# Transformer layer: two feed-forward passes, sparse attention and a gated recurrence

A Trainium2 kernel in Tile, and a series of changes to it. Each change is traced through the code, then its result is given.

`Weights` streams all weights as pieces of up to 1024 columns: the sync queue loads them, the scalar engine writes the high F32R part, the vector engine writes the remainder, and `unit` hands both parts to the products in the order in which they are called. Some chunks of 2048 columns are multiplied with a seven-product scheme whose four forms `p1q3`, `p2`, `q5p7` and `q4p6` share one raw tile. Partial sums accumulate in PSUM tiles of one bank each, four of tag `mm` and four of tag `bp`. Background generators advance one step whenever `unit` moves to a new piece. Tile adds the semaphores and hands out slots, while the tensor, sync and GpSimd queues keep the order of the code.

## The inputs

The reference program's inputs, by name, type and shape:

~~~text
x: float32 [1, 256, 2048]
positions: int32 [1, 256]
ffn1_w_in: float32 [1, 2048, 11264]
ffn1_w_out: float32 [1, 5632, 2048]
ln1_g: float32 [1, 2048]
ln1_b: float32 [1, 2048]
w_in: float32 [1, 2048, 13392]
conv_w: float32 [1, 4, 2560]
conv_b: float32 [1, 2560]
lru_wa: float32 [1, 16, 160, 160]
lru_ba: float32 [1, 2560]
lru_wx: float32 [1, 16, 160, 160]
lru_bx: float32 [1, 2560]
lru_lambda: float32 [1, 2560]
w_attn_branch: float32 [1, 2048, 2048]
w_rnn_branch: float32 [1, 2560, 2048]
w_out: float32 [1, 2048, 2048]
ln2_g: float32 [1, 2048]
ln2_b: float32 [1, 2048]
ffn2_w_in: float32 [1, 2048, 11264]
ffn2_w_out: float32 [1, 5632, 2048]
ln3_g: float32 [1, 2048]
ln3_b: float32 [1, 2048]
~~~

## The kernel

This version passes the check below. Parts that the changes do not touch are left out, as marked.

~~~python
from collections import deque
from contextlib import ExitStack, nullcontext
import concourse.bass as bass
import concourse.tile as tile
from concourse import mybir
from concourse._compat import with_exitstack
F32 = mybir.dt.float32
F32R = mybir.dt.float32r
I32 = mybir.dt.int32
AF = mybir.ActivationFunctionType
OP = mybir.AluOpType
AX = mybir.AxisListType.X
P = 128
S = 256
D = 2048
FF = 5632
NK = D // P
NKF = FF // P
NBK = NKF // 2
SEGS = ((0, 2), (2, 6), (6, 10), (10, 14), (14, 18), (18, 22))
NH = 16
NKV = 4
NIH = 16
RNN = 2560
NR = RNN // P
EPS = 1e-5
ALPHA = 2.0 ** 0.25
THETA = 500000.0
TOPK = 64
NEG = -1e30
TAKEN = -3e38
ATT_SCALE = 128.0 ** -0.5
WI_SCALE = 16.0 ** -0.5 * 64.0 ** -0.5
LRU_C = 8.0
GRP = 4
TPG = NR // GRP
COLS = {}
_n = 0
for _k, _w in (("ln1_g", NK), ("ln1_b", NK), ("ln2_g", NK), ("ln2_b", NK), ("conv_w", 4 * NR),
               ("conv_b", NR), ("ba", NR), ("bx", NR), ("lam", NR)):
    COLS[_k] = (_n, _w)
    _n += _w
NCOLS = _n
LAG = 2
U_BUFS = 53
Z_BUFS = 1
T_BUFS = 8
RAW_BUFS = 5
RAWF_BUFS = 3
WS_BUFS = 1
HL_BUFS = 5
AHEAD = 4
LOADS = 6
FORMS = ("p1q3", "p2", "q5p7", "q4p6")
PIECE = 1024
THREE = (1, 2, 3)
BANKS = {"c": (0, 1), "p1q3": (2, 0), "p2": (0,), "q5p7": (3,), "q4p6": (1, 2)}
FAST_A = (2, 3)
ONE_A = (3,)
def block_plan(chunks, fills, lead=2, n=4, late=True):
    plain = [("c", k) for q in range(n) if q not in chunks for k in (4 * q, 4 * q + 2)]
    forms = [(f, q) for q in chunks for f in FORMS]
    rest = ["o"] * fills
    plan = [(rest.pop(), 0) for _ in range(min(lead, fills))] + plain[:1]
    plain = plain[1:]
    slow = []
    while plain or rest:
        for which in (plain, rest) if late else (rest, plain):
            if which:
                p = which.pop(0)
                slow.append((p, 0) if p == "o" else p)
    if not forms:
        return plan + slow
    step = len(forms) / (len(slow) + 1)
    n = 0
    for i, f in enumerate(forms):
        plan.append(f)
        while len(slow) > n and i + 1 >= (n + 1) * step:
            plan.append(slow[n])
            n += 1
    return plan
def layer_plans(third=(1, 3)):
    plans = [block_plan((), 0)] * 2
    plans += [block_plan(third, 2, 0)] + [block_plan(THREE if n == 4 else (1, 3), 2, 0) for n in (3, 4, 5)]
    plans += [block_plan(THREE, 4, 3)] * (NBK - 6)
    return plans
FILLS = [(g, nb, 2 * p) for g, (b0, b1) in enumerate(SEGS[:-1]) for nb in range(4) for p in range(b1 - b0)]
PLANS = layer_plans()
PLANS2 = layer_plans()
A_ORDER = (6, 7, None, 4, 5, 0, 1, 2, 3)
A_FAST = {b: () if b == 6 else ONE_A if b in (5, 1) else FAST_A for b in range(8)}
GATE_FAST = ((), (), (), (3,), FAST_A, FAST_A, (), ())
YA_FAST = ((), (0, 1), (0, 1), (0, 1))
YR_FAST = ((0, 1), (0, 1), (0,), (0,))
MG_FAST = ((), (0, 1), (0,))
YA_FORMS = (0, 1)
YR_FORMS = (0, 1)
MG_FORMS = (0, 1)
LAG_MG = (7, 3)
assert all(sum(f == "o" for p in q for f, _ in p) == len(FILLS) for q in (PLANS, PLANS2))
OUT_LAST = ([(nb, k) for nb in (0, 1) for k in (0, 2, 4)] + [(nb, 6) for nb in (0, 1)]
            + [(nb, k) for nb in (2, 3) for k in (0, 2, 4, 6)])
LAG_T = (7, 6)
LAG_LN = 4
WIDE = (4, 3, 2)
WARM = 10
LAG_ROPE = 5
def pairs(w):
    return w.rearrange("p (h q) -> p q h", h=2)
class Weights:
    def __init__(self, nc, pool, pieces, on_piece):
        self.nc, self.pool, self.on_piece = nc, pool, on_piece
        self.fast_pool = None
        self.wide = None
        self.wides = set()
        self.pieces = pieces
        self.raw = {}
        self.sums = {}
        self.hl = {}
        self.loaded = 0
        self.split = 0
        self.cur = -1
        self.limit = None
        self.off = 0
    def key(self, i):
        ap, form = self.pieces[i]
        return id(ap) if form else i
    def size(self, i):
        ap, form = self.pieces[i]
        return ap.shape[1] if not form else 512 if form == "p2" else PIECE
    def load_to(self, i, between=None):
        nc = self.nc
        while self.loaded <= min(i, len(self.pieces) - 1):
            ap, form = self.pieces[self.loaded]
            k = self.key(self.loaded)
            if k not in self.raw:
                n = ap.shape[1]
                if form:
                    t = self.fast_pool.tile([P, 2 * PIECE], F32, name=f"rf{self.loaded}", tag="rf", bufs=RAWF_BUFS)
                else:
                    t = self.pool.tile([P, PIECE], F32, name=f"raw{self.loaded}", tag="raw", bufs=RAW_BUFS)
                self.raw[k] = t
                if between:
                    between(self.loaded)
                if self.loaded:
                    nc.sync.dma_start(t[:, :n], ap)
                else:
                    nc.sync.dma_start(t[:, :n // 2], ap[:, :n // 2])
                    nc.sync.dma_start(t[:, n // 2:n], ap[:, n // 2:])
            self.loaded += 1
    def prefetch(self, n):
        nc = self.nc
        done = self.loaded
        for i in range(self.loaded, len(self.pieces)):
            ap, form = self.pieces[i]
            if form and self.key(i) not in self.raw:
                self.loaded, n = i, n - 1
                self.load_to(i)
                if not n:
                    break
        self.loaded = done
    def operand(self, k, form):
        v = self.nc.vector
        b = self.raw[k].rearrange("p (r j c) -> p j r c", r=4, j=4)
        if form == "p1q3":
            t = self.fast_pool.tile([P, PIECE], F32, name=f"ws{self.split}", tag="ws", bufs=WS_BUFS)
            t = self.sums[k] = t.rearrange("p (f r c) -> p f r c", f=2, r=4)
            v.tensor_tensor(t, b[:, 0:4:3], b[:, 1:2].to_broadcast([P, 2, 4, P]), op=OP.add)
            return b[:, 0:4:3]
        t = self.sums[k]
        if form == "p2":
            v.tensor_tensor(b[:, 1], t[:, 1], b[:, 0], op=OP.add)
            return b[:, 2:3]
        if form == "q5p7":
            v.tensor_tensor(b[:, 0], b[:, 1], b[:, 2], op=OP.add)
            return t
        del self.sums[k]
        return b[:, 0:2]
    def split_to(self, i, step=PIECE):
        nc = self.nc
        while self.split <= min(i, len(self.pieces) - 1):
            form = self.pieces[self.split][1]
            self.load_to(self.split)
            k = self.key(self.split)
            if self.split in self.wides:
                h, l = ([self.wide() for _ in range(2)] for _ in range(2))
                for c in range(2):
                    src = self.raw[k][:, c * 512:(c + 1) * 512]
                    nc.scalar.activation(h[c], src, AF.Copy)
                    nc.vector.tensor_tensor(l[c], src, h[c], op=OP.subtract)
                self.hl[self.split] = (h, l)
                del self.raw[k]
                self.split += 1
                continue
            h, l = (self.pool.tile([P, PIECE], F32R, name=f"w{s}{self.split}", tag=f"w{s}", bufs=HL_BUFS)
                    for s in "hl")
            n = self.size(self.split)
            if form:
                parts = [(self.operand(k, form), *(x[:, :n].rearrange("p (f r c) -> p f r c", r=4, c=P)
                                                   for x in (h, l)))]
            else:
                parts = [tuple(x[:, q:min(n, q + step)] for x in (self.raw[k], h, l)) for q in range(0, n, step)]
            for src, hp, lp in parts:
                self.last_h = nc.scalar.activation(hp, src, AF.Copy)
                self.last = nc.vector.tensor_tensor(lp, src, hp, op=OP.subtract)
            self.hl[self.split] = (h, l)
            if form in (None, FORMS[-1]):
                del self.raw[k]
            self.split += 1
    def unit(self, n):
        if self.cur < 0 or self.off == self.size(self.cur):
            self.hl.pop(self.cur, None)
            self.cur += 1
            self.off = 0
            self.load_to(self.cur + AHEAD + LOADS)
            self.split_to(self.limit or self.cur + AHEAD)
            self.on_piece()
        h, l = self.hl[self.cur]
        o = self.off
        self.off += n
        assert self.off <= self.size(self.cur)
        if self.cur in self.wides:
            return pairs(h[o // 512]), pairs(l[o // 512])
        if n == P:
            return h[:, o:o + n], l[:, o:o + n]
        if n == 512:
            return pairs(h[:, o:o + n]), pairs(l[:, o:o + n])
        f, r = divmod(o // S, 2)
        return tuple(v[:, f * 512:(f + 1) * 512].rearrange("p (h r c) -> p r c h", h=2, r=2)[:, r] for v in (h, l))
class Background:
    def __init__(self):
        self.lanes = {}
    def add(self, lane, gen, width=1):
        self.lanes.setdefault(lane, [deque(), [], width])[0].append(gen)
    def step(self):
        for lane in list(self.lanes):
            queue, active, width = self.lanes[lane]
            for g in list(active):
                if next(g, StopIteration) is StopIteration:
                    active.remove(g)
            if len(active) < width and queue:
                g = queue.popleft()
                if next(g, StopIteration) is not StopIteration:
                    active.append(g)
    def busy(self, lane):
        return lane in self.lanes and bool(self.lanes[lane][0] or self.lanes[lane][1])
    def drain(self, *lanes):
        while any(self.busy(l) for l in lanes):
            self.step()
class Lazy:
    def __init__(self, n, per, make, ahead=1, early=0):
        self.n, self.per, self.make, self.ahead, self.early = n, per, make, ahead, early
        self.tiles = []
        self.made = 0
        self.halves = None
    def __len__(self):
        return self.n
    def __getitem__(self, k):
        while self.made < min(self.n // self.per, (k + self.early) // self.per + 1 + self.ahead):
            self.tiles += self.make(self.made)
            self.made += 1
        return self.tiles[k]
@with_exitstack
def tile_layer(ctx, tc, x_fm, x_tm, pos, f1a, f1o, wA, wki, wB, wG, lru, wab, wrb, wo, f2a, f2o,
               cols_d, ln1_g, ln1_b, ln2_g, ln2_b, ln3_g, ln3_b, out):
    nc = tc.nc
    pool = ctx.enter_context(tc.tile_pool(name="sb", bufs=1))
    spill = ctx.enter_context(tc.tile_pool(name="dr", bufs=1, space=bass.MemoryType.DRAM))
    psum = ctx.enter_context(tc.tile_pool(name="ps", bufs=1, space=bass.MemoryType.PSUM))
    ctx.enter_context(tc.manual_schedule(engines={mybir.EngineType.PE, mybir.EngineType.SP, mybir.EngineType.Pool}))
    V, A, T, G = nc.vector, nc.scalar, nc.tensor, nc.gpsimd
    count = [0]
    def name(s):
        count[0] += 1
        return f"{s}{count[0]}"
    def U(s="u", dt=F32):
        return pool.tile([P, 512], dt, name=name(s), tag="u", bufs=U_BUFS)
    def UHL(s):
        return U(s, F32R).rearrange("p (a t) -> p a t", a=2)
    def T1(s="t"):
        return temps.tile([P, S], F32, name=name(s), tag="t", bufs=T_BUFS)
    def SM(n, s="s", dt=F32):
        return pool.tile([P, 32], dt, name=name(s), tag="sm", bufs=21)[:, :n]
    def C(shape, s, dt=F32):
        return pool.tile(shape, dt, name=s)
    def MM():
        return psum.tile([P, 512], F32, name=name("mm"), tag="mm", bufs=4)
    def BP():
        return psum.tile([P, 512], F32, name=name("bp"), tag="bp", bufs=4)
    bg = Background()
    pieces = []
    def plain(aps):
        for ap in aps:
            for o in range(0, ap.shape[1], PIECE):
                pieces.append((ap[:, o:min(ap.shape[1], o + PIECE)], None))
    def block_pieces(ap, plan, fills=None, fo=None):
        chunk = {}
        for f, k in plan:
# ... lines 299 to 304 left out
            else:
                if k not in chunk:
                    chunk[k] = ap[:, k * 2048:(k + 1) * 2048]
                pieces.append((chunk[k], f))
    def ffn_pieces(fa, fo, plans):
        fills = iter(FILLS)
        for n, plan in enumerate(plans):
            block_pieces(fa[n], plan, fills, fo)
        for nb, k in OUT_LAST:
            k += 2 * SEGS[-1][0]
            plain([fo[nb][:, k * 512:k * 512 + PIECE]])
    wides = set()
    def wide(n):
        wides.update(range(len(pieces) - n, len(pieces)))
# ... lines 319 to 327 left out
    RX, RG = 0, NR
# ... lines 329 to 340 left out
    for b in range(6, 8):
        block_pieces(wG[b], block_plan(GATE_FAST[b], 0, 0))
    for b in range(4):
        block_pieces(wrb[b], block_plan(YR_FAST[b], 0, 0, NR // 4))
    for nb in range(3):
        block_pieces(wo[nb], block_plan(MG_FAST[nb], 0, 0))
    plain([wo[3]])
    wide(WIDE[1])
    ffn_pieces(f2a, f2o, PLANS2)
    wide(WIDE[2])
    W = Weights(nc, pool, pieces, bg.step)
    W.wide = lambda: U("wd", F32R)
    W.wides = wides
    W.fast_pool = ctx.enter_context(tc.tile_pool(name="f1", bufs=1))
    temps = ctx.enter_context(tc.tile_pool(name="t", bufs=1))
    xraw = [U("x") for _ in range(NK // 2)]
    def warm_up():
        raw, t = U("wu"), U("wu", F32R)
        V.memset(raw, 1.0)
        V.tensor_copy(t, raw)
        for _ in range(WARM):
            ps = BP()
            T.matmul(ps, t[:, :P], t, start=True, stop=True)
    warm_up()
    def load_x_fm(k2):
        nc.sync.dma_start(xraw[k2], x_fm[:, k2 * 512:(k2 + 1) * 512])
    def split_x(k2):
        r = []
        for c in range(2):
            src = xraw[k2][:, c * S:(c + 1) * S]
            hl = UHL("xs")
            A.activation(hl[:, 0], src, AF.Copy)
            V.tensor_tensor(hl[:, 1], src, hl[:, 0], op=OP.subtract)
            r.append(hl)
        return r
# ... lines 376 to 390 left out
    G.memset(mhalf, -0.5)
    def col(k, i):
        o, w = COLS[k]
        return cols[:, o + i:o + i + 1]
# ... lines 395 to 402 left out
    def first_consts():
        V.tensor_scalar(ident, jp, 0.0, None, op0=OP.is_equal)
        yield
# ... lines 406 to 482 left out
    with tc.manual_schedule():
        for k2 in range(4):
            xs += split_x(k2)
            W.split_to(k2, (256, 512, PIECE, PIECE)[k2])
        for k2 in range(4, NK // 2):
            xs += split_x(k2)
    def later(gen, ins):
        while True:
            with tc.issue_after(ins):
                if next(gen, StopIteration) is StopIteration:
                    return
            yield
    def left(src, forms, k):
        s = U("sf")
        a = [v.rearrange("p (t c) -> p t c", t=2) for v in src]
        q = s.rearrange("p (f c) -> p f c", f=4)
        V.tensor_tensor(q[:, 0], a[0][:, 1], a[1][:, 1], op=OP.subtract)
        V.tensor_tensor(q[:, 2], a[0][:, 0], a[0][:, 1], op=OP.subtract)
        V.tensor_tensor(q[:, 1], q[:, 0], a[0][:, 0], op=OP.subtract)
        V.tensor_tensor(q[:, 3], a[1][:, 0], q[:, 1], op=OP.add)
        h, l = U("sh", F32R), U("sl", F32R)
        A.activation(h, s, AF.Copy)
        V.tensor_tensor(l, s, h, op=OP.subtract)
        forms[k] = h, l
    def left_x(forms):
        for q in THREE:
            for k in (2 * q, 2 * q + 1):
                left((xraw[k][:, :S], xraw[k][:, S:]), forms, k)
                yield
    def left_later(src, forms, k):
        yield
        left(src, forms, k)
    def left_again(x, forms, chunks, lag=0):
        for _ in range(lag):
            yield
        for k in (2 * q + r for q in chunks for r in range(2)):
            f = [T1(), T1()]
            for c in range(2):
                V.tensor_tensor(f[c], x[2 * k + c][:, 0], x[2 * k + c][:, 1], op=OP.add)
            if not lag:
                yield
            left(f, forms, k)
            yield
    xf = {}
# ... lines 527 to 529 left out
    Y = [[None] * 4 for _ in range(2)]
# ... lines 531 to 543 left out
    def row(v, nb, s):
        t = U(s)
        G.dma_start(t, bass.AP(tensor=v.tensor, offset=v.offset + nb * 512, ap=[[0, P], [1, 512]]))
        return t
    def residual(g, b, away=None):
        for nb in range(4):
# ... lines 550 to 555 left out
            for t in range(2):
# ... lines 557 to 560 left out
                yield
    def mmB(ps, x, w, first, last):
        T.matmul(ps, w[0], x.rearrange("p a t -> p (a t)"), start=first, stop=False)
        T.matmul(ps[:, :S], w[1], x[:, 0], start=False, stop=last)
    def blockB(x):
        ps = BP()
        for k in range(len(x)):
            mmB(ps, x[k], W.unit(P), k == 0, k == len(x) - 1)
        return ps
    def three(ps, xh, xl, w, start, stop):
        ps = ps.rearrange("p (q h) -> p q h", h=2)
        T.matmul(ps, xh, w[0], start=start, stop=False)
        T.matmul(ps, xh, w[1], start=False, stop=False)
        T.matmul(ps, xl, w[0], start=False, stop=stop)
    def halves_of(x, t):
        return x[:, 0, t * P:(t + 1) * P], x[:, 1, t * P:(t + 1) * P]
    def tokens(ps, x, t, w, start, stop):
        three(ps, *halves_of(x, t), w, start, stop)
    def together(ops):
        ops = [(ps.rearrange("p (q h) -> p q h", h=2), *rest) for ps, *rest in ops]
        for ps, xh, xl, w, start, stop in ops:
            T.matmul(ps, xh, w[0], start=start, stop=False)
            T.matmul(ps, xl, w[0], start=False, stop=False)
        for ps, xh, xl, w, start, stop in ops:
            T.matmul(ps, xh, w[1], start=False, stop=stop)
# ... lines 586 to 600 left out
    def blockF(x, forms, plan, fill):
        c = e = None
        first, last = {}, {}
        for i, (f, k) in enumerate(plan):
            for b in BANKS.get(f, ()):
                first.setdefault(b, i)
                last[b] = i
        skip = 0
        if getattr(x, "halves", None):
            c = [MM(), MM()]
            eager(x, c)
            skip = 4
        for i, (form, k) in enumerate(plan):
            if i < skip:
                continue
            if form == "o":
                fill()
                continue
            if not c:
                c = [MM(), MM()]
            start, stop = ([f.get(b) == i for b in range(4)] for f in (first, last))
            if form == "c":
                together([(c[t], *halves_of(x[j], t), w, start[t] and j == k, stop[t] and j > k)
                          for j, w in ((j, W.unit(512)) for j in (k, k + 1)) for t in range(2)])
                continue
            if not e:
                e = [BP(), BP()]
            c11, c12, c21 = c[0][:, :S], c[0][:, S:], c[1][:, :S]
            p1, p6, p7, q5 = e[0][:, :S], e[0][:, S:], e[1][:, :S], e[1][:, S:]
            fs = [forms[2 * k + r] for r in range(2)]
            def xop(i, t):
                return [tuple(x[4 * k + 2 * r + i][:, a, t * P:(t + 1) * P] for a in range(2)) for r in range(2)]
            def sop(i):
                return [tuple(v[:, i * P:(i + 1) * P] for v in fs[r]) for r in range(2)]
            def run(ps, ops, start, stop):
                return [(ps, *ops[r], W.unit(S), start and r == 0, stop and r == 1) for r in range(2)]
            if form == "p1q3":
                together(run(p1, xop(0, 0), start[2], stop[2]) + run(c12, sop(3), start[0], stop[0]))
            elif form == "p2":
                together(run(c11, xop(1, 0), start[0], stop[0]))
            elif form == "q5p7":
                together(run(q5, sop(0), start[3], False) + run(p7, sop(2), False, stop[3]))
            else:
                together(run(c21, xop(1, 1), start[1], stop[1]) + run(p6, sop(1), start[2], stop[2]))
        return c, e
    def blockA(x, finish=None, lag=0, ln=None):
        ps = [MM(), MM()]
        n = len(x)
        def half(t, k, w):
            tokens(ps[t], x[k], t, w, k == 0, k == n - 1)
        k = 0
        if getattr(x, "halves", None):
            eager(x, ps)
            k = 8
        lead = 2 * lag
        ranges = [(k, k + 2) for k in range(k, n, 2)]
        if finish:
            ranges = ranges[:-lag] + [(n - lead, n)]
        for k0, k1 in ranges:
            ws = []
            for k in range(k0, k1):
                ws.append(W.unit(512))
                half(0, k, ws[-1])
            if finish and k1 == n:
                finish(ps)
            for k in range(k0, k1):
                if ln and k == n - (1 if n == 8 else 2):
                    ln.half(0)
                half(1, k, ws[k - k0])
        return ps
    def sumB(ps):
        t = T1()
        A.activation(t, ps[:, S:], AF.Copy)
        s = T1()
        V.tensor_tensor(s, ps[:, :S], t, op=OP.add)
        return s
    def split(dst, f):
        A.activation(dst[:, 0], f, AF.Copy)
        V.tensor_tensor(dst[:, 1], f, dst[:, 0], op=OP.subtract)
    stats = {}
    def new_stats(widths=(24, 24)):
        stats["st"] = [SM(30, "st")[:, :n] for n in widths]
    def y_add(ps, nb, t):
        y = Y[t][nb]
        V.scalar_tensor_tensor(y, ps[t], 0.5, y, op0=OP.mult, op1=OP.add)
        V.bn_stats(stats["st"][t][:, nb * 6:nb * 6 + 6], y)
# ... lines 687 to 701 left out
    class InnerNorm(Norm):
        def __init__(self, gk, bk, fast, after):
            self.gk, self.bk, self.fast, self.after = gk, bk, fast, after
            self.hs = Lazy(NK, 4, self.block, 1, 2)
            self.forms = {}
            self.hs.halves = self
        def half(self, t):
            with tc.high_priority():
                self.emit(t)
# ... lines 711 to 735 left out
        def norm(self, nb, t):
            y = Y[t][nb]
            V.tensor_scalar(y, y, self.mv[t], self.r[t], op0=OP.subtract, op1=OP.mult)
        def scaled(self, f, src, k, by_v):
            if by_v:
                V.tensor_scalar(f, src, col(self.gk, k), col(self.bk, k), op0=OP.mult, op1=OP.add)
            else:
                A.activation(f, src, AF.Identity, scale=col(self.gk, k), bias=col(self.bk, k))
        def out(self, k, hl, f, src):
            self.scaled(f, src, k, k % 2)
            split(hl, f)
# ... lines 747 to 769 left out
    class OuterNorm(Norm):
        last = True
        def __init__(self, g, b):
            self.g, self.b, self.rows = g, b, []
        def load(self):
            for v in (self.g, self.b):
                t = W.fast_pool.tile([P, D], F32, name=name("row"), tag="rf", bufs=RAWF_BUFS)
                G.tensor_copy(t[:, :1], stats["st"][1][:, 6:7])
                for o in range(0, D, PIECE):
                    G.dma_start(t[:, o:o + PIECE], bass.AP(tensor=v.tensor, offset=v.offset + o, ap=[[0, P], [1, PIECE]]))
                self.rows.append([t[:, nb * 512:(nb + 1) * 512] for nb in range(4)])
            A.activation(SM(1), stats["st"][1][:, 6:7], AF.Sqrt)
        def finish(self):
# ... lines 783 to 785 left out
            for nb, o, w in ((0, 0, 512), (1, 0, S), (1, S, S)):
                ps = sums[nb, o] = BP()[:, :w]
                T.matmul(ps, ident, self.rows[1][nb][:, o:o + w], start=True, stop=False)
            def first(t, nb):
                y = Y[t][nb]
                V.scalar_tensor_tensor(y, y, self.mv[t], self.rows[0][nb], op0=OP.subtract, op1=OP.mult)
            def second(t, nb, o=0, w=512):
                y = Y[t][nb][:, o:o + w]
                V.scalar_tensor_tensor(y, y, self.r[t], self.rows[1][nb][:, o:o + w], op0=OP.mult, op1=OP.add)
                leave(t, nb, o, w)
            def leave(t, nb, o=0, w=512):
                nc.sync.dma_start(out[t * P:(t + 1) * P, nb * 512 + o:nb * 512 + o + w], Y[t][nb][:, o:o + w])
# ... lines 798 to 803 left out
            def by_pe(nb, o=0, w=512):
                ps, y = sums[nb, o], Y[1][nb][:, o:o + w]
                T.matmul(ps, diag, y, start=False, stop=True)
                A.activation(y, ps, AF.Copy)
# ... lines 808 to 819 left out
    def last_blocks(x, done):
        n = len(x)
        def stats_of(*a):
            with tc.high_priority():
                done(*a)
# ... lines 825 to 842 left out
        for h in range(2):
# ... lines 844 to 847 left out
            with tc.high_priority():
                V.scalar_tensor_tensor(y, d[1 + h][:, :S], 0.5, y, op0=OP.mult, op1=OP.add)
                V.bn_stats(stats["st"][1][:, 18 + 6 * h:24 + 6 * h], y)
    def out_product(x, ln, forms=None, pair=False):
        def done(nb, ps, t):
            y_add(ps, nb, t)
            if nb == 3:
                ln.chain(t)
        def end(ps, t):
            with tc.high_priority():
                done(3, ps, t)
# ... lines 859 to 886 left out
    def ffn(x, forms, ln, plans):
        def gate(c, e, g, i, lag, plain):
            z = W.fast_pool.tile([P, 4 * S], F32, name=name("z"), tag="z", bufs=Z_BUFS)
# ... lines 890 to 918 left out
        g = [[None] * (2 * (b1 - b0)) for b0, b1 in SEGS]
        first = g[0]
        fills = iter(FILLS)
        open_ps = []
        def fill():
            s, nb, k0 = next(fills)
            if k0 == 0:
                open_ps[:] = MM(), MM()
            together([(open_ps[t], *halves_of(g[s][k], t), w, k == 0, k == len(g[s]) - 1)
                      for k, w in ((k, W.unit(512)) for k in (k0, k0 + 1)) for t in range(2)])
            if k0 + 2 == len(g[s]):
                for t in range(2):
                    u = W.fast_pool.tile([P, 512], F32, name=name("yd"), tag="yd", bufs=2)
                    A.activation(u, open_ps[t], AF.Copy, scale=0.5)
                    G.dma_start(Y[t][nb], u, accum_op=OP.add)
        for s, (b0, b1) in enumerate(SEGS):
            for n in range(b0, b1):
                if 2 < n < 6:
                    MM(), MM()
                c, e = blockF(x, forms, plans[n], fill)
                task = gate(c, e, g[s], 2 * (n - b0), LAG_T[n == NBK - 1], ("c", 0) in plans[n])
                with tc.high_priority():
                    next(task)
                bg.add("gate", task)
        new_stats((24, 30) if ln.last else (24, 24))
        out_product(g[-1], ln, pair=True)
    away = [[spill.tile([P, 512], F32, name=name("ys")) for _ in range(4)] for _ in range(2)]
    def put_away():
        for nb in range(4):
            for t in range(2):
                yield
                G.dma_start(away[t][nb], Y[t][nb])
    ln = InnerNorm("ln1_g", "ln1_b", FAST_A, lambda: bg.add("y", put_away()))
    ffn(xs, xf, ln, PLANS)
    hs = ln.hs
    qT, kT, v, qiT = [None] * 8, [None] * 2, [None] * 2, [None] * 4
# ... lines 955 to 971 left out
    def idx_tab(tab, t):
        return tab[:, t].rearrange("p (a b) -> p a b", b=2)[:, :, 0]
    def heads_T(stg, dst, d0, half):
        for t in range(2):
            vw = stg[t].rearrange("p (h d) -> p h d", d=P if half == 16 else 64)
            if half == 16:
                rope(vw, 16, cs[:, t], sn[:, t])
            else:
                rope(vw, 8, idx_tab(cs, t), idx_tab(sn, t))
            yield
        for _ in range(LAG_ROPE):
            yield
        for c2 in range(2):
            ps = BP()
            for c in range(2):
                for t in range(2):
                    T.transpose(ps[:, c * S + t * P:c * S + (t + 1) * P],
                                stg[t][:, (2 * c2 + c) * P:(2 * c2 + c + 1) * P], ident)
            yield
            u = U("hT")
            A.activation(u, ps, AF.Copy)
            dst[d0 + c2] = u
        yield
    def stage(ps):
        r = []
        for t in range(2):
            u = U("stg")
            A.activation(u, ps[t], AF.Copy)
            r.append(u)
        return r
    def joined(c, e):
        s = [U("stg") for _ in range(2)]
        p1, p6, p7, q5 = e[0][:, :S], e[0][:, S:], e[1][:, :S], e[1][:, S:]
        A.activation(s[0][:, :S], p1, AF.Copy)
        V.tensor_tensor(s[0][:, S:], s[0][:, :S], p6, op=OP.add)
        V.tensor_tensor(s[1][:, :S], s[0][:, S:], p7, op=OP.add)
        V.tensor_tensor(s[0][:, S:], q5, s[0][:, S:], op=OP.subtract)
        V.tensor_tensor(s[1][:, S:], q5, s[1][:, :S], op=OP.subtract)
        for t in range(2):
            V.tensor_tensor(s[t], s[t], c[t], op=OP.add)
        return s
    def ki_task(s):
        ps = BP()
        for t in range(2):
            T.transpose(ps[:, t * P:(t + 1) * P], s[:, t * P:(t + 1) * P], ident)
        yield
        k2 = T1("k2")
        for t in range(2):
            A.activation(k2[:, t * P:t * P + 64], ps[:, t * P:t * P + 64], AF.Copy)
            V.tensor_scalar(wi[:, t], ps[:, t * P + 64:t * P + 80], WI_SCALE, None, op0=OP.mult)
        for t in range(2):
            rope(k2[:, t * P:t * P + 64].rearrange("p (h d) -> p h d", h=1), 8, idx_tab(cs, t), idx_tab(sn, t))
            V.tensor_copy(k2[:, t * P + 64:(t + 1) * P], k2[:, t * P:t * P + 64])
        for _ in range(LAG_ROPE):
            yield
        ps = BP()
        for t in range(2):
            T.transpose(ps[:, t * P:(t + 1) * P], k2[:, t * P:(t + 1) * P], ident)
        yield
        A.activation(kiT, ps[:, :S], AF.Copy)
    def indexer(t):
        nk = (t + 1) * P
        sc = bias[:, t * P:t * P + nk]
        for u in range(4):
# ... lines 1036 to 1052 left out
            for h in range(4 * u, 4 * u + 4):
                w = wi[:, t, h:h + 1]
                src = rls[h % 2][:, (h // 2 % 2) * S:(h // 2 % 2) * S + nk]
                if h == 0:
                    V.tensor_scalar(sc, src, w, None, op0=OP.mult)
                else:
                    V.scalar_tensor_tensor(sc, src, w, sc, op0=OP.mult, op1=OP.add)
        yield
        V.tensor_tensor(sc[:, t * P:], sc[:, t * P:], tri, op=OP.add)
        m8 = SM(8)
        for i in range(TOPK // 8):
            V.max(m8, sc)
            V.match_replace(sc, m8, sc, TAKEN)
            if i % 2:
                yield
        bt = bias[:, t * P:t * P + nk]
        V.tensor_scalar(bt, sc, TAKEN, NEG, op0=OP.not_equal, op1=OP.mult)
        V.tensor_tensor(bt[:, t * P:], bt[:, t * P:], tri, op=OP.add)
        done.add(t)
    ya = [None] * NH
    done = set()
    def head(h):
        g = h // (NH // NKV)
        while len(done) < 2 or kT[1] is None or v[1] is None or qT[h // 2] is None:
            yield
        q = qT[h // 2][:, (h % 2) * S:(h % 2 + 1) * S]
        k = kT[g // 2][:, (g % 2) * S:(g % 2 + 1) * S]
        ps = BP()
        T.matmul(ps[:, :P], q[:, :P], k[:, :P], start=True, stop=True)
        T.matmul(ps[:, P:3 * P], q[:, P:], k, start=True, stop=True)
        yield
        s = U("s")[:, :3 * P]
        nm = SM(2)
        sm = SM(2)
        part = (s[:, :P], s[:, P:])
        for t in range(2):
            a, b = t * P, (1 + 2 * t) * P
            V.tensor_tensor_reduce(s[:, a:b], ps[:, a:b], bias[:, a:b], -ATT_SCALE, -2 * NEG, OP.add, OP.min,
                                   nm[:, t:t + 1])
        yield
        for t in range(2):
            A.activation(part[t], part[t], AF.Exp, scale=-1.0, bias=nm[:, t:t + 1], accum_out=sm[:, t:t + 1])
        yield
        V.reciprocal(sm, sm)
        for t in range(2):
            V.tensor_scalar(part[t], part[t], sm[:, t:t + 1], None, op0=OP.mult)
        yield
        ps = BP()
        for c in range(3):
            T.transpose(ps[:, c * P:(c + 1) * P], s[:, c * P:(c + 1) * P], ident)
        yield
        pT = U("pT")[:, :3 * P]
        A.activation(pT, ps[:, :3 * P], AF.Copy)
        yield
        ps = BP()
        T.matmul(ps[:, :S], v[0][:, g * P:(g + 1) * P], pT[:, :S], start=True, stop=False)
        T.matmul(ps[:, P:S], v[1][:, g * P:(g + 1) * P], pT[:, S:], start=False, stop=True)
        yield
        hl = UHL("ya")
        A.activation(hl[:, 0], ps[:, :S], AF.Copy)
        V.tensor_tensor(hl[:, 1], ps[:, :S], hl[:, 0], op=OP.subtract)
        ya[h] = hl
    for i, b in enumerate(A_ORDER):
        if b is None:
            bg.add("rope", ki_task(sumB(blockB(hs))))
            bg.add("rope", indexer(0))
            continue
        stg = stage(blockA(hs)) if i == 0 else joined(*blockF(hs, ln.forms, block_plan(A_FAST[b], 0, 0), None))
        if b >= 6:
            bg.add("rope", heads_T(stg, qiT, (b - 6) * 2, 8))
        elif b == 5:
            v[0], v[1] = stg
        elif b == 4:
            bg.add("qk", heads_T(stg, kT, 0, 16))
        else:
            bg.add("qk", heads_T(stg, qT, 2 * b, 16))
    def token_tiles():
        return [[spill.tile([P, 512], F32, name=name("gd")) for _ in range(2)] for _ in range(4)]
    ga, gr = token_tiles(), token_tiles()
    gate_forms = ln.forms
    ln = None
    def product(x, forms, fast):
        c, e = blockF(x, forms, block_plan(fast, 0, 0, len(x) // 4), None)
        return (joined(c, e), True) if e else (c, False)
    def gate_block(b):
        s, own = product(hs, gate_forms, GATE_FAST[b])
        dst = (ga + gr)[b]
        for t in range(2):
            u = s[t] if own else U("gt")
            A.activation(u, s[t], AF.Tanh, scale=0.5)
            G.dma_start(dst[t], u)
    def fetch(src):
        r = []
        for t in range(2):
            u = U("gf")
            G.dma_start(u, src[t])
            r.append(u)
        return r
# ... lines 1151 to 1167 left out
    yr = [None] * NR
    def recur(tiles, last):
        for todo in (tiles[:3], tiles[3:]):
            with tc.issue_after(last.ins):
# ... lines 1172 to 1179 left out
        for i, xg, vw in tiles:
# ... lines 1181 to 1186 left out
            yield
            hl = UHL("yr")
            split(hl, p1)
            yr[i] = hl
            yield
    def halves(v):
        return v.rearrange("p (h q) -> p h q", h=2)
    def mm3(ps, x, w, first, last):
        ps = ps.rearrange("p (q h) -> p q h", h=2)
        xh, xl = pairs(x[:, 0]), pairs(x[:, 1])
        T.matmul(ps, w[0], xh, start=first, stop=False)
        T.matmul(ps, w[0], xl, start=False, stop=False)
        T.matmul(ps, w[1], xh, start=False, stop=last)
    def in_order(ps):
        return ps.rearrange("p (q h) -> p h q", h=2)
    def strips(banks, x):
        ws = W.unit(P), W.unit(P)
        rows = [slice(32 * c, 32 * c + 32) for c in range(GRP)]
        for n, w in enumerate(ws):
            outs = [b[:, n * S:(n + 1) * S].rearrange("p (q h) -> p q h", h=2) for b in banks]
            for i, j in ((0, 0), (0, 1), (1, 0)):
                for r, ps in zip(rows, outs):
                    T.matmul(ps, w[i][r], pairs(x[r, j]), start=n == i == j == 0, stop=False)
    def block3(x):
        ps = MM()[:, :S]
        for k in range(len(x)):
            mm3(ps, x[k], W.unit(P), k == 0, k == len(x) - 1)
        return in_order(ps)
    xgs, xcs, tiles = {}, {}, []
    def gated(i, vw, t):
        last = A.activation(vw[:, :S], vw[:, S:], AF.Tanh, scale=sp2[:, i:i + 1], bias=sp2[:, i:i + 1])
        V.scalar_tensor_tensor(xgs[i][:, :S], t, 1.0, xgs[i][:, :S], op0=OP.add, op1=OP.mult)
        tiles.append((i, xgs[i], vw))
        return last
    for j in range(NR + LAG):
        if j < NR:
            s = block3(hs)
            xg = U("xg")
            xc = xg[:, :S]
            A.activation(halves(xc), s, AF.Identity, scale=col("conv_w", 3 * NR + j), bias=col("conv_b", j))
            raw = T1()
            A.activation(halves(raw), s, AF.Copy)
            for tap in (2, 1, 0):
                sh = 3 - tap
                V.scalar_tensor_tensor(xc[:, sh:], raw[:, :S - sh], col("conv_w", tap * NR + j), xc[:, sh:],
                                       op0=OP.mult, op1=OP.add)
            hl = UHL("xc")
            split(hl, xc)
            xgs[j] = xg
            xcs[j] = hl
            A.activation(halves(xg[:, S:]), block3(hs), AF.Gelu_apprx_tanh)
        if j >= LAG:
            i = j - LAG
            g, c = divmod(i, TPG)
            if c == 0:
                banks = [BP() for _ in range(GRP)]
                strips(banks, xcs[i])
                continue
            ps = banks[c - 1]
            for n in range(2):
                mm3(ps[:, n * S:(n + 1) * S], xcs[i], W.unit(P), False, n == 1)
            vw, t = U("vw"), T1()
            A.activation(halves(vw[:, S:]), in_order(ps[:, :S]), AF.Tanh, scale=0.5, bias=hba[:, i:i + 1])
            A.activation(halves(t), in_order(ps[:, S:]), AF.Tanh, scale=0.5, bias=hbx[:, i:i + 1])
            gated(i, vw, t)
            if c == TPG - 1:
# ... lines 1253 to 1303 left out
    ln = InnerNorm("ln2_g", "ln2_b", THREE, lambda: bg.add("main", residual(ln2_g, ln2_b)))
    out_product(mg, ln, mg_forms)
    mg = mg_forms = None
    ffn(ln.hs, ln.forms, OuterNorm(ln3_g, ln3_b), PLANS2)
def _layout(x, positions, ffn1_w_in, ffn1_w_out, ln1_g, ln1_b, w_in, conv_w, conv_b, lru_wa, lru_ba,
            lru_wx, lru_bx, lru_lambda, w_attn_branch, w_rnn_branch, w_out, ln2_g, ln2_b, ffn2_w_in,
            ffn2_w_out, ln3_g, ln3_b):
    import numpy as np
    def c(a):
        return np.ascontiguousarray(a)
    def paired(v, fast):
        n, _, nk, _ = v.shape
        out = np.empty((n, P, nk * 512), v.dtype)
        for b in range(n):
            out[b] = v[b].reshape(P, nk, 256, 2).transpose(0, 1, 3, 2).reshape(P, -1)
            for q in fast[b]:
                u = v[b][:, 4 * q:4 * q + 4].reshape(P, 2, 2, 2, P, 2)
                out[b][:, q * 2048:(q + 1) * 2048] = u.transpose(0, 5, 1, 2, 3, 4).reshape(P, -1)
        return out
    def f_in(w, plans):
        fast = [sorted({k for f, k in plan if f in FORMS}) for plan in plans]
        return paired(w.reshape(NK, P, 2, NBK, 256).transpose(3, 1, 0, 2, 4).reshape(NBK, P, NK, 512), fast)
    def f_out(w):
        return paired(w.reshape(NKF, P, 4, 512).transpose(2, 1, 0, 3), [()] * 4)
    def a_blocks(w, fast):
        n = w.shape[1] // 512
        nk = w.shape[0] // P
        return paired(w.reshape(nk, P, n, 512).transpose(2, 1, 0, 3), fast)
    def b_blocks(w):
        nk, n = w.shape[0] // P, w.shape[1] // P
        v = w.reshape(nk, P, n, P).transpose(2, 0, 1, 3).reshape(nk * n // 16, 16, P, P)
        return c(v.transpose(0, 2, 1, 3)).reshape(nk * n // 16, P, 2048)
    w = w_in[0]
    ki = np.zeros((D, P), w.dtype)
# ... lines 1338 to 1354 left out
    def pc(vec, n):
        return vec.reshape(n, P).T
    def pr(vec):
        return pc(vec.reshape(-1)[order], NR)
# ... lines 1359 to 1372 left out
def kernel(**inputs):
# ... lines 1374 to 1378 left out
    args = [nc.dram_tensor(k, a.shape, mybir.dt.from_np(a.dtype), kind="ExternalInput").ap()
            for k, a in arrays.items()]
    args.append(nc.dram_tensor("out", (S, D), F32, kind="ExternalOutput").ap())
# ... lines 1382 to 1386 left out
~~~

## The check

Each version is built for the chip and then run in the instruction-level simulator with its race detector on. The run must end, and the outputs must be finite and agree with the reference within bounds. A version can fail by a data race (a PSUM bank conflict among them), a semaphore race, a deadlock, NaN or inf, wrong values, a read of memory that it has not written, or a refusal by the build. The simulator fills memory that was never written with NaN and refuses most reads of bytes that still belong to an earlier tile. Tile gives a tile its slot at its first write; tiles of one tag take their slots in the order in which the code first writes them, while other ready work may be reordered; a deadlock over slots is found when the kernel is built.

## Change 1, to the kernel above

~~~diff
--- before.py
+++ after.py
@@ -641,7 +641,7 @@
             elif form == "q5p7":
                 together(run(q5, sop(0), start[3], False) + run(p7, sop(2), False, stop[3]))
             else:
-                together(run(c21, xop(1, 1), start[1], stop[1]) + run(p6, sop(1), start[2], stop[2]))
+                together(run(p6, sop(1), start[2], stop[2]) + run(c21, xop(1, 1), start[1], stop[1]))
         return c, e
     def blockA(x, finish=None, lag=0, ln=None):
         ps = [MM(), MM()]
@@ -933,6 +933,8 @@
                     G.dma_start(Y[t][nb], u, accum_op=OP.add)
         for s, (b0, b1) in enumerate(SEGS):
             for n in range(b0, b1):
+                if n == 5 and ln.last:
+                    bg.add("left", left_again(x, forms, (0,)))
                 if 2 < n < 6:
                     MM(), MM()
                 c, e = blockF(x, forms, plans[n], fill)
~~~

The change issues the `p6` products before the `c21` products in the `q4p6` form, and queues `left_again` on chunk 0 in the second feed-forward pass. Two things are to be checked: whether the two halves of a `q4p6` piece come out of `W.unit` in the order p6, c21, and whether the tag `u` tiles that `left` takes for chunk 0 fit in `U_BUFS` without a deadlock.

`run` calls `W.unit(S)` inside its list, and Python evaluates the left side of `+` first. So the first `run` takes the units with `f` = 0, columns 0 to 511 of the piece, and the second takes `f` = 1. Call the four raw blocks B0 to B3. The form `p2` left B0+B1+B3 in `b[:, 1]`, and `q5p7` put B0+B1+B2+B3 in `b[:, 0]`. For `q4p6`, `operand` returns `b[:, 0:2]`, so the four-block sum comes out first. That sum belongs to `c21` with `xop(1, 1)`, and the three-block sum to `p6` with `sop(1)`. The changed line gives each the other's weights: `p6` gains `sop(1)` times B2 and `c21` loses `xop(1, 1)` times B2. `joined` carries `p6` into three of the four quarters.

`left_again` calls `left` for `k` 0 and 1, each taking `sf`, `sh` and `sl`. The plans name only chunks 1 to 3, so no product reads these forms. The last access of all six tiles is a vector subtraction inside `left`, which returns the slots without any product. The swapped weights alone spoil every fast chunk.

Verdict: it gives wrong values.

Result: the version gave wrong values.

~~~text
output 0 (1, 256, 2048): relative error 8.182e-01 (under 2e-2 is asked for); farthest at (0, 226, 12): 13.6329984664917 for -24.85740089416504
~~~

## Change 2, to the kernel above

~~~diff
--- before.py
+++ after.py
@@ -1070,6 +1070,7 @@
         V.tensor_tensor(bt[:, t * P:], bt[:, t * P:], tri, op=OP.add)
         done.add(t)
     ya = [None] * NH
+    shares = {}
     done = set()
     def head(h):
         g = h // (NH // NKV)
@@ -1101,17 +1102,36 @@
         for c in range(3):
             T.transpose(ps[:, c * P:(c + 1) * P], s[:, c * P:(c + 1) * P], ident)
         yield
-        pT = U("pT")[:, :3 * P]
-        A.activation(pT, ps[:, :3 * P], AF.Copy)
-        yield
+        c = h % 2
+        if c == 0:
+            shares[h // 2] = U("ph", F32R), U("pl", F32R), U("pt", F32R)
+        ph, pl, pt = shares[h // 2]
+        pt = pt.rearrange("p (i c t) -> p i c t", i=2, c=2)
+        for src, hp, lp in ((ps[:, :S], ph[:, c * S:(c + 1) * S], pl[:, c * S:(c + 1) * S]),
+                            (ps[:, S:3 * P], pt[:, 0, c], pt[:, 1, c])):
+            A.activation(hp, src, AF.Copy)
+            V.tensor_tensor(lp, src, hp, op=OP.subtract)
+        yield
+        if c == 0:
+            return
         ps = BP()
-        T.matmul(ps[:, :S], v[0][:, g * P:(g + 1) * P], pT[:, :S], start=True, stop=False)
-        T.matmul(ps[:, P:S], v[1][:, g * P:(g + 1) * P], pT[:, S:], start=False, stop=True)
-        yield
-        hl = UHL("ya")
-        A.activation(hl[:, 0], ps[:, :S], AF.Copy)
-        V.tensor_tensor(hl[:, 1], ps[:, :S], hl[:, 0], op=OP.subtract)
-        ya[h] = hl
+        by_head = ps.rearrange("p (t c) -> p c t", c=2)
+        first, last = (w.rearrange("p (t c) -> p t c", c=2) for w in (ps, ps[:, S:]))
+        ph, pl = pairs(ph), pairs(pl)
+        pt = pt.rearrange("p i c t -> p i t c")
+        (vh0, vl0), (vh1, vl1) = ([w[:, g * P:(g + 1) * P] for w in vs] for vs in v)
+        T.matmul(first, vh0, ph, start=True, stop=False)
+        T.matmul(first, vh0, pl, start=False, stop=False)
+        T.matmul(first, vl0, ph, start=False, stop=False)
+        T.matmul(last, vh1, pt[:, 0], start=False, stop=False)
+        T.matmul(last, vh1, pt[:, 1], start=False, stop=False)
+        T.matmul(last, vl1, pt[:, 0], start=False, stop=True)
+        del shares[h // 2]
+        yield
+        for i in range(2):
+            hl = UHL("ya")
+            split(hl, by_head[:, i])
+            ya[h - 1 + i] = hl
     for i, b in enumerate(A_ORDER):
         if b is None:
             bg.add("rope", ki_task(sumB(blockB(hs))))
@@ -1121,7 +1141,10 @@
         if b >= 6:
             bg.add("rope", heads_T(stg, qiT, (b - 6) * 2, 8))
         elif b == 5:
-            v[0], v[1] = stg
+            for t in range(2):
+                v[t] = U("vh", F32R), U("vl", F32R)
+                A.activation(v[t][0], stg[t], AF.Copy)
+                V.tensor_tensor(v[t][1], stg[t], v[t][0], op=OP.subtract)
         elif b == 4:
             bg.add("qk", heads_T(stg, kT, 0, 16))
         else:
~~~

The change forms the attention-times-value products for two heads at once, from high and low F32R parts of the probabilities and of `v`. Two things are to be checked: whether `first`, `last` and `by_head` place each head, token and key tile in the right columns of `ps`, and whether the longer-lived `ph`, `pl`, `pt` and `v` tiles fit in `U_BUFS` without a deadlock.

`pairs(ph)` indexes query and then head, and `first` puts query t of head c at column 2t + c. Only the third transpose holds key tile 1, and its queries are those of tile 1. `last` starts at column 256, which is 2 × 128, so its local t is query 128 + t, and `pt[:, i]` has the same (t, c) order. The first product writes all 512 columns with `start=True`; the other five add to them. `by_head[:, i]` reads columns 2t + i and goes to `ya[h - 1 + i]`, with `h` odd. Both heads have one `g`, since `h // 4` agrees.

An even head's `s` is last read by its transposes, before the shares are taken. A pair thus holds at most `ph`, `pl`, `pt` and the odd `s`: four. With one pair under way, beside it stand, apart from the tiles of `gate_block`, 16 `hs`, 8 form tiles of `FAST_A`, at most 2 `kT`, 4 `v` tiles and, with m pairs done, at most 8 - m `qT` and 2m `ya`. At m = 7 that is at most 45, and with the four 49 of 53. The shares end at the six products, ahead of the two `ya`, and those products need no later tile.

Verdict: it passes the check.

Result: the version passed the check.

## Change 3, to the kernel above

~~~diff
--- before.py
+++ after.py
@@ -1199,6 +1199,10 @@
         T.matmul(ps, w[1], xh, start=False, stop=last)
     def in_order(ps):
         return ps.rearrange("p (q h) -> p h q", h=2)
+    def wide3(ps, x, w, first, last):
+        both = x.rearrange("p a (h q) -> p a q h", h=2)
+        T.matmul(ps.rearrange("p (a q h) -> p a q h", a=2, h=2), w[0], both, start=first, stop=False)
+        T.matmul(ps[:, :S].rearrange("p (q h) -> p q h", h=2), w[1], pairs(x[:, 0]), start=False, stop=last)
     def strips(banks, x):
         ws = W.unit(P), W.unit(P)
         rows = [slice(32 * c, 32 * c + 32) for c in range(GRP)]
@@ -1208,10 +1212,12 @@
                 for r, ps in zip(rows, outs):
                     T.matmul(ps, w[i][r], pairs(x[r, j]), start=n == i == j == 0, stop=False)
     def block3(x):
-        ps = MM()[:, :S]
+        ps = MM()
         for k in range(len(x)):
-            mm3(ps, x[k], W.unit(P), k == 0, k == len(x) - 1)
-        return in_order(ps)
+            wide3(ps, x[k], W.unit(P), k == 0, k == len(x) - 1)
+        t = T1()
+        V.tensor_reduce(halves(t), ps.rearrange("p (a q h) -> p h q a", a=2, h=2), op=OP.add, axis=AX)
+        return t
     xgs, xcs, tiles = {}, {}, []
     def gated(i, vw, t):
         last = A.activation(vw[:, :S], vw[:, S:], AF.Tanh, scale=sp2[:, i:i + 1], bias=sp2[:, i:i + 1])
~~~

The change lets `block3` multiply high and low inputs in one matmul over a full bank, then sums the two halves into a `T1` tile. Two things are to be checked: whether `wide3` starts all 512 columns of `ps` once and accumulates every product after that, and whether the flat `t` agrees in shape and order with the `halves` views that the callers' activations write.

`MM()` is 512 fp32 columns, one bank. The first matmul of `wide3` views it as `(a q h)` and writes all 512: the high weights times the high inputs at `a` = 0 and times the low inputs at `a` = 1. It has `start=first`, true only for `k` = 0. The second adds the low weights times the high inputs to `ps[:, :S]` with `start=False`. By the Trainium skill's PSUM page, a `first_mm` matmul clears the bank's bits and overwrites its output, and a later one adds where a bit is set. Each column is therefore overwritten once and then accumulated, and the three partial products all reach the sum.

The reduction reads `ps` as `p h q a`, sums the two `a` values, and writes `halves(t)`, so token h·128 + q sits in column h·128 + q of `t`. `halves(xc)`, `halves(raw)` and `halves(xg[:, S:])` regroup 256 contiguous columns without reordering them, and the flat `t` names 256 in the same order. The activations pair element by element. The only readers of `t` are those activations. One of them writes `raw`, a later `T1` tile, which the three taps read into `xc` and need no further `T1` tile for; with `T_BUFS` = 8 there is room for both, so both slots return.

Verdict: it passes the check.

Result: the version passed the check.

## Change 4, to the kernel above

~~~diff
--- before.py
+++ after.py
@@ -115,7 +115,9 @@
         self.wides = set()
         self.pieces = pieces
         self.raw = {}
-        self.sums = {}
+        self.added = 0
+        self.by_dma = set()
+        self.on_vector = 0
         self.hl = {}
         self.loaded = 0
         self.split = 0
@@ -159,23 +161,28 @@
                 if not n:
                     break
         self.loaded = done
+    def add_to(self, i):
+        while self.added <= min(i, self.loaded - 1):
+            ap, form = self.pieces[self.added]
+            if form == FORMS[0] and self.added >= self.on_vector:
+                k = self.key(self.added)
+                self.nc.gpsimd.dma_start(self.raw[k][:, :512], ap[:, 512:1024], accum_op=OP.add)
+                self.by_dma.add(k)
+            self.added += 1
     def operand(self, k, form):
         v = self.nc.vector
-        b = self.raw[k].rearrange("p (r j c) -> p j r c", r=4, j=4)
+        b = self.raw[k].rearrange("p (j c) -> p j c", j=4)
         if form == "p1q3":
-            t = self.fast_pool.tile([P, PIECE], F32, name=f"ws{self.split}", tag="ws", bufs=WS_BUFS)
-            t = self.sums[k] = t.rearrange("p (f r c) -> p f r c", f=2, r=4)
-            v.tensor_tensor(t, b[:, 0:4:3], b[:, 1:2].to_broadcast([P, 2, 4, P]), op=OP.add)
-            return b[:, 0:4:3]
-        t = self.sums[k]
+            if k not in self.by_dma:
+                v.tensor_tensor(b[:, 0], b[:, 0], b[:, 1], op=OP.add)
+            return b[:, 1:3]
         if form == "p2":
-            v.tensor_tensor(b[:, 1], t[:, 1], b[:, 0], op=OP.add)
-            return b[:, 2:3]
+            v.tensor_tensor(b[:, 2], b[:, 0], b[:, 2], op=OP.subtract)
+            return b[:, 3:4]
         if form == "q5p7":
-            v.tensor_tensor(b[:, 0], b[:, 1], b[:, 2], op=OP.add)
-            return t
-        del self.sums[k]
-        return b[:, 0:2]
+            v.tensor_tensor(b[:, 1:4:2], b[:, 1:4:2], b[:, 2:3].to_broadcast([P, 2, 512]), op=OP.subtract)
+            return b[:, 0:2]
+        return b[:, 2:4]
     def split_to(self, i, step=PIECE):
         nc = self.nc
         while self.split <= min(i, len(self.pieces) - 1):
~~~

The change gives `operand` new in-place sums and differences over a different chunk layout, drops the `ws` tile, and adds an `add_to` method for accumulating DMAs. Two things are to be checked: whether the weights that `operand` returns for each form match `_layout`, `left` and the products in `blockF`, and whether its views have the shape of the `h` and `l` views in `split_to`.

`paired` ends in `u.transpose(0, 5, 1, 2, 3, 4)`. A chunk is then four groups of 512 columns, one per column parity and `r`, and each group holds the four operand blocks of 128 columns; the old `(r j c)` view read exactly that. The new view `p (j c) -> p j c` takes each whole group for one block. So `v.tensor_tensor(b[:, 0], b[:, 0], b[:, 1], op=OP.add)` adds groups 0 and 1, the same blocks of different input tiles. For `p1q3`, `p1` receives `b[:, 1]`, columns 512 to 1023. Its first unit takes columns 512 to 639 and 768 to 895, weights of input tiles 4q + 2 and 4q + 3, and multiplies them by `x[4 * k]`.

The views in `split_to` are 2 × 4 × 128 against a `src` of 2 × 512, and 1 × 4 × 128 against 1 × 512 for `p2`. Counts and element order agree, so `h` and `l` hold just what `operand` returned. `add_to` has no caller, so the vector addition always runs. There is a second fault: `q4p6` now returns its three-block result first, yet `blockF` gives that half to `c21`. `p1q3` comes earlier in `FORMS`, so its product is wrong first.

Verdict: it gives wrong values.

Result: the version gave wrong values.

~~~text
output 0 (1, 256, 2048): relative error 1.320e+00 (under 2e-2 is asked for); farthest at (0, 253, 849): -24.704212188720703 for 30.179967880249023
~~~

## Change 5, on top of change 3

~~~diff
--- before.py
+++ after.py
@@ -42,18 +42,21 @@
     _n += _w
 NCOLS = _n
 LAG = 2
-U_BUFS = 53
+U_BUFS = 54
 Z_BUFS = 1
 T_BUFS = 8
 RAW_BUFS = 5
 RAWF_BUFS = 3
-WS_BUFS = 1
 HL_BUFS = 5
 AHEAD = 4
 LOADS = 6
+ADDS = 3
 FORMS = ("p1q3", "p2", "q5p7", "q4p6")
 PIECE = 1024
+QUADS = [1, 0, 3, 2]
 THREE = (1, 2, 3)
+FOUR = (1, 2, 3, 0)
+ALL = (7, 9, 11, 13, 15, 17, 19)
 BANKS = {"c": (0, 1), "p1q3": (2, 0), "p2": (0,), "q5p7": (3,), "q4p6": (1, 2)}
 FAST_A = (2, 3)
 ONE_A = (3,)
@@ -82,7 +85,7 @@
 def layer_plans(third=(1, 3)):
     plans = [block_plan((), 0)] * 2
     plans += [block_plan(third, 2, 0)] + [block_plan(THREE if n == 4 else (1, 3), 2, 0) for n in (3, 4, 5)]
-    plans += [block_plan(THREE, 4, 3)] * (NBK - 6)
+    plans += [block_plan(FOUR if n in ALL else THREE, 4, 3) for n in range(6, NBK)]
     return plans
 FILLS = [(g, nb, 2 * p) for g, (b0, b1) in enumerate(SEGS[:-1]) for nb in range(4) for p in range(b1 - b0)]
 PLANS = layer_plans()
@@ -115,7 +118,9 @@
         self.wides = set()
         self.pieces = pieces
         self.raw = {}
-        self.sums = {}
+        self.added = 0
+        self.by_dma = set()
+        self.on_vector = 0
         self.hl = {}
         self.loaded = 0
         self.split = 0
@@ -159,28 +164,34 @@
                 if not n:
                     break
         self.loaded = done
+    def add_to(self, i):
+        while self.added <= min(i, self.loaded - 1):
+            ap, form = self.pieces[self.added]
+            if form == FORMS[0] and self.added >= self.on_vector:
+                k = self.key(self.added)
+                self.nc.gpsimd.dma_start(self.raw[k][:, :512], ap[:, 512:1024], accum_op=OP.add)
+                self.by_dma.add(k)
+            self.added += 1
     def operand(self, k, form):
         v = self.nc.vector
-        b = self.raw[k].rearrange("p (r j c) -> p j r c", r=4, j=4)
+        b = self.raw[k].rearrange("p (j c) -> p j c", j=4)
         if form == "p1q3":
-            t = self.fast_pool.tile([P, PIECE], F32, name=f"ws{self.split}", tag="ws", bufs=WS_BUFS)
-            t = self.sums[k] = t.rearrange("p (f r c) -> p f r c", f=2, r=4)
-            v.tensor_tensor(t, b[:, 0:4:3], b[:, 1:2].to_broadcast([P, 2, 4, P]), op=OP.add)
-            return b[:, 0:4:3]
-        t = self.sums[k]
+            if k not in self.by_dma:
+                v.tensor_tensor(b[:, 0], b[:, 0], b[:, 1], op=OP.add)
+            return b[:, 1:3]
         if form == "p2":
-            v.tensor_tensor(b[:, 1], t[:, 1], b[:, 0], op=OP.add)
-            return b[:, 2:3]
+            v.tensor_tensor(b[:, 2], b[:, 0], b[:, 2], op=OP.subtract)
+            return b[:, 3:4]
         if form == "q5p7":
-            v.tensor_tensor(b[:, 0], b[:, 1], b[:, 2], op=OP.add)
-            return t
-        del self.sums[k]
-        return b[:, 0:2]
+            v.tensor_tensor(b[:, 1:4:2], b[:, 1:4:2], b[:, 2:3].to_broadcast([P, 2, 512]), op=OP.subtract)
+            return b[:, 0:2]
+        return b[:, 2:4]
     def split_to(self, i, step=PIECE):
         nc = self.nc
         while self.split <= min(i, len(self.pieces) - 1):
             form = self.pieces[self.split][1]
             self.load_to(self.split)
+            self.add_to(self.split)
             k = self.key(self.split)
             if self.split in self.wides:
                 h, l = ([self.wide() for _ in range(2)] for _ in range(2))
@@ -196,8 +207,7 @@
                     for s in "hl")
             n = self.size(self.split)
             if form:
-                parts = [(self.operand(k, form), *(x[:, :n].rearrange("p (f r c) -> p f r c", r=4, c=P)
-                                                   for x in (h, l)))]
+                parts = [(self.operand(k, form), *(x[:, :n].rearrange("p (f c) -> p f c", c=512) for x in (h, l)))]
             else:
                 parts = [tuple(x[:, q:min(n, q + step)] for x in (self.raw[k], h, l)) for q in range(0, n, step)]
             for src, hp, lp in parts:
@@ -213,6 +223,7 @@
             self.cur += 1
             self.off = 0
             self.load_to(self.cur + AHEAD + LOADS)
+            self.add_to(self.cur + AHEAD + ADDS)
             self.split_to(self.limit or self.cur + AHEAD)
             self.on_piece()
         h, l = self.hl[self.cur]
@@ -351,6 +362,7 @@
     W = Weights(nc, pool, pieces, bg.step)
     W.wide = lambda: U("wd", F32R)
     W.wides = wides
+    W.on_vector = sum(len(p) for p in PLANS[:4])
     W.fast_pool = ctx.enter_context(tc.tile_pool(name="f1", bufs=1))
     temps = ctx.enter_context(tc.tile_pool(name="t", bufs=1))
     xraw = [U("x") for _ in range(NK // 2)]
@@ -496,16 +508,16 @@
         s = U("sf")
         a = [v.rearrange("p (t c) -> p t c", t=2) for v in src]
         q = s.rearrange("p (f c) -> p f c", f=4)
-        V.tensor_tensor(q[:, 0], a[0][:, 1], a[1][:, 1], op=OP.subtract)
-        V.tensor_tensor(q[:, 2], a[0][:, 0], a[0][:, 1], op=OP.subtract)
+        V.tensor_tensor(q[:, 0], a[0][:, 1], a[1][:, 1], op=OP.add)
+        V.tensor_tensor(q[:, 2], a[0][:, 1], a[0][:, 0], op=OP.subtract)
         V.tensor_tensor(q[:, 1], q[:, 0], a[0][:, 0], op=OP.subtract)
-        V.tensor_tensor(q[:, 3], a[1][:, 0], q[:, 1], op=OP.add)
+        V.tensor_tensor(q[:, 3], a[1][:, 0], q[:, 1], op=OP.subtract)
         h, l = U("sh", F32R), U("sl", F32R)
         A.activation(h, s, AF.Copy)
         V.tensor_tensor(l, s, h, op=OP.subtract)
         forms[k] = h, l
     def left_x(forms):
-        for q in THREE:
+        for q in FOUR:
             for k in (2 * q, 2 * q + 1):
                 left((xraw[k][:, :S], xraw[k][:, S:]), forms, k)
                 yield
@@ -641,7 +653,7 @@
             elif form == "q5p7":
                 together(run(q5, sop(0), start[3], False) + run(p7, sop(2), False, stop[3]))
             else:
-                together(run(c21, xop(1, 1), start[1], stop[1]) + run(p6, sop(1), start[2], stop[2]))
+                together(run(p6, sop(1), start[2], stop[2]) + run(c21, xop(1, 1), start[1], stop[1]))
         return c, e
     def blockA(x, finish=None, lag=0, ln=None):
         ps = [MM(), MM()]
@@ -933,6 +945,8 @@
                     G.dma_start(Y[t][nb], u, accum_op=OP.add)
         for s, (b0, b1) in enumerate(SEGS):
             for n in range(b0, b1):
+                if n == 5 and ln.last:
+                    bg.add("left", left_again(x, forms, (0,)))
                 if 2 < n < 6:
                     MM(), MM()
                 c, e = blockF(x, forms, plans[n], fill)
~~~

The change adopts new in-place weight forms, moves some additions to accumulating DMAs, re-signs `left`, reorders `q4p6`, and adds chunk 0 to some plans. Two things are to be checked: whether the chunk columns written by `paired` in `_layout` are those that `operand` reads as `(j c)`, and whether the forms of chunk 0 are ready in time and fit in `U_BUFS`.

`paired` still ends in `u.transpose(0, 5, 1, 2, 3, 4)`: a chunk is four groups of 512 columns, one per column parity and `r`, each holding four operand blocks of 128. `QUADS` is defined, but the diff gives it no reader. `operand` now reads `(j c)`, one operand block per 512 columns. Its vector addition, or the DMA from `ap[:, 512:1024]` into `[:, :512]`, therefore adds the same blocks of two different input tiles. `p1` receives `b[:, 1]`; its first unit takes columns 512 to 639 and 768 to 895, weights of input tiles 4q + 2 and 4q + 3, against `x[4 * k]`. Every fast chunk is multiplied by the wrong weights, from the first `p1q3` on.

Chunk 0 is first read in block 7. In the second pass `left_again` is queued at `n == 5` and yields four times; blocks 5 and 6 start 14 and 18 pieces, one background step each, so the forms exist in time. Eight `Y`, sixteen input and sixteen form tiles stand, leaving 14 of 54 slots, enough for eight `g` tiles of one segment and six of the next. The layout alone decides.

Verdict: it gives wrong values.

Result: the version gave wrong values.

~~~text
output 0 (1, 256, 2048): relative error 7.257e-01 (under 2e-2 is asked for); farthest at (0, 244, 1817): -21.431819915771484 for 6.822510242462158
~~~
